# A change to a kernel

A Trainium2 kernel in Tile. Each change is traced through the code before it is run; then its result is given, and at the end why.

## The inputs

From the reference program:

~~~python
D_MODEL = 1024
BATCH = 1
SEQ = 512
DEPTH = 2
ROPE_THETA = 10000.0
QBLOCK = 128
NORM_EPS = 1e-6
NEG_INF = -1e30
MLA_HEADS = 8
MLA_Q_LORA = 384
MLA_KV_LORA = 256
MLA_NOPE = 64
MLA_ROPE = 32
MLA_V = 64
SWA_HEADS = 8
SWA_KV_HEADS = 2
SWA_HD = 64
SWA_WINDOW = 128
DIFF_HEADS = 4
DIFF_HD = 64
FOX_HEADS = 8
FOX_HD = 64
FORGET_BIAS_MEAN = 3.0
EVEN_WIDTH = MLA_HEADS * MLA_V + SWA_HEADS * SWA_HD
ODD_WIDTH = DIFF_HEADS * 2 * DIFF_HD + FOX_HEADS * FOX_HD
EVEN_SPLITS = [MLA_Q_LORA, MLA_KV_LORA, MLA_ROPE, SWA_HEADS * SWA_HD,
               SWA_KV_HEADS * SWA_HD, SWA_KV_HEADS * SWA_HD, EVEN_WIDTH]
ODD_SPLITS = [DIFF_HEADS * 2 * DIFF_HD, DIFF_HEADS * 2 * DIFF_HD, DIFF_HEADS * 2 * DIFF_HD,
              FOX_HEADS * FOX_HD, FOX_HEADS * FOX_HD, FOX_HEADS * FOX_HD, FOX_HEADS, ODD_WIDTH]
EVEN_IN = sum(EVEN_SPLITS)
ODD_IN = sum(ODD_SPLITS)
DEPTH_2 = 1
HEAD_DIM = D_MODEL // 16
NSA_HEADS = 6
NSA_KV_GROUPS = 2
CMP_BLOCK = 32
CMP_STRIDE = 16
def setup_inputs(seed=0):
    out = dict(first_inputs(seed))
    for name, value in second_inputs(seed + 1).items():
        if name != "x":
            out[name + "_2"] = value
    return out
def setup_inputs(seed=0):
    import zlib
    import numpy as np
    out = dict(_drawn_inputs(seed))
    spreads = {}
    factors = {'b_ada': 2.783,
     'g_pre': 4.689,
     'g_post': 5.957,
     'ev_q_norm': 8.0,
     'ev_kv_norm': 8.0,
     'ev_sinks': 8.0,
     'od_subln': 8.0,
     'cmp_pos_2': 8.0,
     'w_ck1_2': 4.346,
     'w_ck2_2': 4.326,
     'hg_norm_w_2': 5.814,
     'rel_bias_2': 4.435}
    for name, (base, spread) in spreads.items():
        noise = np.random.default_rng([zlib.crc32(name.encode()), seed]).standard_normal(out[name].shape)
        drawn = base * np.exp(spread * noise) if base else spread * noise
        out[name] = jnp.asarray(drawn.astype(out[name].dtype))
    for name, factor in factors.items():
        out[name] = (out[name] * factor).astype(out[name].dtype)
    return out
~~~

## The kernel

This version passes the check below. Parts that the changes do not touch are left out, as marked.

~~~python
import heapq
import math
from collections import deque
from contextlib import ExitStack
import numpy as np
import concourse.bass as bass
from concourse import mybir
F32 = mybir.dt.float32
F32R = mybir.dt.float32r
AF = mybir.ActivationFunctionType
ALU = mybir.AluOpType
AX = mybir.AxisListType
PSUM = bass.MemoryType.PSUM
T = 512
D = 1024
NEG = -1e30
class Kern:
    def __init__(self, ctx, tc, I, O):
        self.tc, self.nc, self.I, self.O = tc, tc.nc, I, O
        self.sb = ctx.enter_context(tc.tile_pool(name="sb", bufs=1))
# ... lines 21 to 42 left out
    def t(self, shape, tag, bufs=1, dt=F32):
        bufs = self.BUFS.get(tag, bufs)
        tag, bufs = self.ring(tag, bufs)
        self.n += 1
        return self.sb.tile(shape, dt, tag=tag, bufs=bufs, name=f"{tag}_{self.n}")
    def ring(self, tag, bufs):
        if tag not in self.RR or bufs == 1:
            return tag, bufs
        i = self.rr.get(tag, 0)
# ... lines 52 to 55 left out
        tag, bufs = self.ring(tag, self.PB[tag])
# ... lines 57 to 60 left out
    def load(self, name, shape, tag, bufs=1):
# ... lines 62 to 71 left out
    def split(self, hi, lo, src, eng="act"):
        if eng == "act":
            self.nc.scalar.copy(hi, src)
        elif eng == "pool":
# ... lines 76 to 79 left out
    def wload(self, src, tag=None):
# ... lines 81 to 88 left out
        with self.tc.high_priority(offset=self.WP):
# ... lines 90 to 94 left out
            eng = self.nc.gpsimd if self.wm[1] == "pool" else self.nc.vector
            eng.tensor_tensor(lo[:, :n], raw[:, :n], hi[:, :n].bitcast(F32), ALU.subtract)
# ... lines 97 to 139 left out
    def gemv_acc(self, acc, raw, k, eng="dve"):
        c = self.cond[:, k:k + 1]
        if eng == "pool":
# ... lines 143 to 189 left out
    HE = ('dve', 'dve')
    CP = 60
    LAG = 1
    def hgen(self, b, xb, rows=None):
# ... lines 194 to 198 left out
        for h in range(2):
            if rows is not None:
                s = slice(512 * h, 512 * h + 512)
                nc.vector.scalar_tensor_tensor(xr[:, s], xb[:, s], r, rows[0][:, s], ALU.mult, ALU.mult)
                eng = nc.gpsimd if self.HE[h] == "pool" else nc.vector
                eng.tensor_tensor(xr[:, s], xr[:, s], rows[1][:, s], ALU.add)
# ... lines 205 to 309 left out
    def softmax(self, blocks, smm, add, c, init=None):
# ... lines 311 to 317 left out
        for i, N in enumerate(blocks):
# ... lines 319 to 324 left out
            offs.append(off)
            off += N
        return P, offs, nm, s
    def normalise(self, P, offs, blocks, r):
        for i, N in enumerate(blocks):
            v = P[:, offs[i]:offs[i] + N]
            e = self.NE.get(self.phase, "appp")[i]
# ... lines 332 to 337 left out
    def transp(self, P, offs, kbs):
        hi = self.t([128, 1664], "pth", dt=F32R)
        lo = self.t([128, 1664], "ptl", dt=F32R)
        for i in range(4):
# ... lines 342 to 354 left out
            self.split(v(hi), v(lo), src, self.TH.get(self.phase, ("act",) * 4)[i])
# ... lines 356 to 382 left out
    def trickle(self):
        self.tcr += self.TR.get(self.phase, 0.0)
# ... lines 385 to 390 left out
    def pipe(self, gens, rate):
        active = []
        young = rate in self.YF
        def step(l):
            r = []
            for a in l:
                if next(a, self) is not self:
                    r.append(a)
# ... lines 399 to 414 left out
    def enter(self, phase):
        self.phase = phase
        self.wm = self.WM.get(phase, ("act", "dve"))
        self.WP = self.WPS.get(phase, 200)
# ... lines 419 to 425 left out
    def gates(self, ws, tag, early=0):
# ... lines 427 to 443 left out
        for i in range(early, n):
            self.fq.append(lambda i=i: chunk(i))
# ... lines 446 to 452 left out
        def soon(i, o):
            late.append((i, o))
# ... lines 455 to 542 left out
    def first_h(self, ws, gates):
        nc = self.nc
        x0 = []
        for b in range(4):
            xb = self.t([128, D], "P")
            nc.sync.dma_start(xb, self.xd[b])
            x0.append(xb)
# ... lines 550 to 566 left out
        for c in range(8):
# ... lines 568 to 572 left out
            xT.append(x)
# ... lines 574 to 590 left out
        self.wm = self.WM.get("first", self.wm)
        for i, ks in enumerate(((0, 1, 2), (3, 4, 5), (6, 7))):
            W3.append(self.wload(ws[i]))
# ... lines 594 to 615 left out
        for c in range(8):
# ... lines 617 to 619 left out
            eng = nc.gpsimd if c % 3 == 2 else nc.vector
            eng.tensor_tensor(lo, x, hi.bitcast(F32), ALU.subtract)
# ... lines 622 to 624 left out
        nc, I = self.nc, self.I
# ... lines 626 to 715 left out
    def mla_setup(self, cqn, ckn, kr, cosm, sinm):
        nc, I = self.nc, self.I
# ... lines 718 to 762 left out
        def values():
            LH, LL = S["LH"], S["LL"]
            hi, lo = self.wload(W[:, 768:1792])
            S["V"] = V = [self.t([128, 4, 4, 2, 64], "V", dt=F32R) for _ in range(2)]
            for b in range(4):
                ps = self.p("acc")
                for k in range(2):
                    s = slice(k * 512, (k + 1) * 512)
                    bs = slice(b * 128, (b + 1) * 128)
                    self.mm3(ps, (LH[:, 3 + k, bs], LL[:, 3 + k, bs]), (hi[:, s], lo[:, s]), k == 0, k == 1)
                for i in range(2):
                    v = ps[:, i * 256:i * 256 + 256].rearrange("p (h d) -> p h d", h=4)
                    self.split(V[i][:, b, :, 0, :], V[i][:, b, :, 1, :], v)
        def pair_qk(pr):
# ... lines 777 to 791 left out
            for ab, tl in enumerate((ta, tb)):
# ... lines 793 to 801 left out
                res.append([x[0:96] for x in tl])
            S[pr] = res
        S["pair"] = pair_qk
        self.fq.extend([lambda: latents((0, 1, 2)), lambda: latents((3, 4)), key_rotary, query_rotary, values, lambda: pair_qk(0)][:6 if self.MQ else 5])
# ... lines 806 to 865 left out
    def odd(self):
        nc, I = self.nc, self.I
# ... lines 868 to 920 left out
        def attn_diff(h):
# ... lines 922 to 925 left out
            for ab in range(2):
# ... lines 927 to 935 left out
                res.append((P, sm))
# ... lines 937 to 967 left out
        def proj_fox(pr):
# ... lines 969 to 971 left out
            for ab in range(2):
# ... lines 973 to 975 left out
                q2.append(x)
# ... lines 977 to 1010 left out
    def second(self):
        nc, I = self.nc, self.I
# ... lines 1013 to 1066 left out
        def cmp_hidden(nm):
# ... lines 1068 to 1086 left out
            if nm == "k":
                w2 = self.t([128, 128], "whi")
                nc.sync.dma_start(w2, I["w_c2"][:, 0:128])
# ... lines 1090 to 1092 left out
                self.mm(ps[:, 0:62], w2, x, True, True)
# ... lines 1094 to 1103 left out
        def compressed():
            w2 = self.t([128, 64], "graw")
            nc.sync.dma_start(w2, I["w_c2"][:, 128:192])
# ... lines 1107 to 1109 left out
            for i in range(2):
# ... lines 1111 to 1113 left out
                KCM.append(x)
            ps = self.p("acc")
            for g in range(2):
                self.mm(ps[0:31, 64 * g:64 * g + 64], hid["v"][:, 31 * g:31 * g + 31], w2, g == 0, g == 1)
# ... lines 1118 to 1121 left out
        self.fq.append(tables)
        for i, nm in enumerate("kv"):
            self.fq.append(lambda i=i, nm=nm: cmp_src(nm, W[:, i * 1024:(i + 1) * 1024]))
        for nm in "kv":
            self.fq.append(lambda nm=nm: cmp_hidden(nm))
        vb, vn = [], []
        def mk_vb():
            VB = self.t([128, 4, 4, 2, 64], "V", dt=F32R)
            vb.append(VB)
# ... lines 1131 to 1133 left out
        def mk_vn():
            VN = self.t([128, 2, 4, 2, 2, 64], "V", dt=F32R)
            vn.append(VN)
# ... lines 1137 to 1142 left out
        if self.VBF:
            self.fq.append(mk_vb)
# ... lines 1145 to 1157 left out
        if self.CF:
            self.fq.append(compressed)
        if self.VNF:
            self.fq.append(mk_vn)
# ... lines 1162 to 1271 left out
        nc, I = self.nc, self.I
# ... lines 1273 to 1319 left out
    def hgrn(self, ws, VG, outs):
        nc, I = self.nc, self.I
# ... lines 1322 to 1347 left out
        def head(p):
# ... lines 1349 to 1352 left out
            key = self.t([128, T], "qk")
# ... lines 1354 to 1358 left out
            nc.vector.tensor_tensor(key, L, pf, ALU.subtract)
            nc.scalar.activation(key, key, AF.Exp, bias=l1m[:, cp])
# ... lines 1361 to 1376 left out
            nc.gpsimd.tensor_tensor(K8, K8, key, ALU.mult)
# ... lines 1378 to 1407 left out
            k2 = key.rearrange("p (n t) -> p n t", t=2)
# ... lines 1409 to 1422 left out
            def factors(wd):
                v = lambda x: x.rearrange("p (n h t) -> p n h t", h=2, t=wd)
                cv, qv, kv = v(cs), v(q), v(key)
# ... lines 1426 to 1434 left out
                for ab, eng in ((0, nc.gpsimd), (1, nc.vector)):
# ... lines 1436 to 1438 left out
                    if wd == 64:
                        eng.tensor_tensor(z, x, y, ALU.mult)
                    else:
                        c = lambda a: a.rearrange("p (b n) t -> p b n t", b=4)
                        eng.tensor_tensor(z.rearrange("p b (n t) -> p b n t", t=wd), c(x), c(y), ALU.mult)
# ... lines 1444 to 1477 left out
    def tail(self, w, order, og):
        nc, I = self.nc, self.I
# ... lines 1480 to 1486 left out
        def first(b, ps):
# ... lines 1488 to 1492 left out
            vs.append((v, st))
# ... lines 1494 to 1505 left out
def build(tc, I, O, stage=3):
# ... lines 1507 to 1551 left out
        nc.vector.tensor_copy(K.tri, tr[:, 0:128])
        nc.vector.tensor_copy(K.mones, tr[:, 128:256])
        og = K.second()
        K.tail(I["w_out2"], K.TO, og)
    Plan(tc).pin()
class Plan:
    ENGINES = {"PE": 0, "DVE": 1, "Activation": 2, "Pool": 3, "SP": 4}
    LATENCY = (55, 35, 35, 35, 35)
    BYTES_PER_NS, DMA_LATENCY, LANES = 330.0, 1700.0, 8
    QUANTUM, QUIET = 3413.0, 0.6
    PATH = 0.13
    def __init__(self, tc):
        self.tc = tc
        skip = "BassTilePoolBoundary"
        self.ins = [x for x in tc.nc.cur_bb.bb.instructions if type(x).__name__ != skip]
        self.eng = [self.ENGINES[str(x.engine).split(".")[-1]] for x in self.ins]
        self.masks = {}
        self.acc = [[(w, *self.access(a.bass_ap)) for w, l in ((False, x.ins), (True, x.outs)) for a in l
                     if hasattr(getattr(getattr(a, "bass_ap", None), "tensor", None), "tag_meta")] for x in self.ins]
        self.cost = [self.duration(x, e) for x, e in zip(self.ins, self.eng)]
    def access(self, ap):
        t = ap.tensor
        n = 1
        for s in t.shape[1:]:
            n *= int(s)
        dims = [(int(s), int(c)) for s, c in ap.ap]
        off = int(ap.offset)
        dram = bass.MemoryType.DRAM in str(t.space)
        if dram:
            n *= int(t.shape[0])
            p0, p1 = 0, 1
        else:
            p0, off = divmod(off, n)
            s, c = dims.pop(0)
            p1 = p0 + (c if s else 1)
        key = n, off, tuple(dims)
        if key not in self.masks:
            at = np.array([off])
            for s, c in dims:
                if s:
                    at = (at[:, None] + np.arange(c) * s).ravel()
            m = np.zeros(n, bool)
            m[at[at < n]] = True
            self.masks[key] = m
        return t, p0, p1, self.masks[key]
    def duration(self, x, e):
        kind = type(x).__name__[4:]
        aps = lambda l: [a.bass_ap for a in l if getattr(a, "bass_ap", None) is not None]
        free = lambda ap: math.prod(int(c) for _, c in list(ap.ap)[1:])
        psum = lambda ap: bass.MemoryType.PSUM in str(getattr(ap.tensor, "space", ""))
        I, O = aps(x.ins), aps(x.outs)
        if e == 0:
            n, m = free(I[0]), free(I[1])
            w = 108 if m > 64 else 60
            if x.is_transpose:
                return 275, 112, 0
            if "float32r" in str(x.ins[0].dtype):
                n = max(n / 2.26, w if m > 32 else 50)
                return n + 163, n, n
            w = 2 * max(2 * n / 2.26, w if m > 32 else 30)
            return w + 163, w, 4 * n / 2.26 if n > 8 else 0
        if kind == "DMACopy":
            b = 4 * math.prod(int(c) for _, c in O[0].ap)
            return 0, 550 if b <= 140000 else 330, b
        if kind == "LoadActFuncSet":
            return 1283, 1283, 0
        n = max(free(a) for a in O + I)
        d = [(int(s), int(c)) for s, c in list(O[0].ap)[1:]]
        rough = n > 64 and (d[-1][0] != 1 or d[-1][1] <= 64 and len(d) > 2)
        if e == 2:
            t = 170 + 0.86 * n + (185 if len(O) > 1 else 0) + (22 if kind == "Activation" and not psum(I[0]) else 0)
            return t, t - 95, 0
        if e == 3:
            t = {"Memset": 200 + 0.3 * n, "TensorTensor": (185 + 2.2 * n) * (1.2 if rough else 1),
                 "TensorCopy": 190 + (1.8 if rough else 0.8) * n, "TensorScalarAffineSelect": 290}.get(kind, 290 + 0.76 * n)
            return t, t - 25, 0
        src = bool(I) and psum(I[0])
        wide = sum(free(a) == n for a in I) > 1 or n <= 8
        t = {"Memset": 60 + 0.8 * n, "Reciprocal": 155 + 6.2 * n, "CustomDveAnt": 230 + 1.04 * n, "CopyPredicated": 170 + 1.08 * n,
             "TensorCopy": 150 + (1.05 if src else 0.53) * n,
             "TensorScalarPtr": 150 + (1.1 if wide else 1.05 if src else 0.59) * n}.get(kind, (150 + 1.05 * n) * (1.22 if rough else 1))
        return t, max(t - 80, 120), 0
    def edges(self):
        hard, room, soft = set(), set(), set()
        past, bank, users, table = {}, {}, {}, None
# ... lines 1637 to 1650 stand in the diff
                    l[:] = [q for q in l if not (p0 <= q[2] and q[3] <= p1 and (m is q[4] or not (q[4] & ~m).any()))]
                l.append((i, w, p0, p1, m))
                bank[t.name] = i
                u = users.setdefault(t.name, (t, []))[1]
                if not u or u[-1] != i:
                    u.append(i)
        tags = {}
        for t, u in users.values():
# ... lines 1659 to 1665 stand in the diff
            for k, (t, u) in enumerate(l):
                if k:
                    soft.add((l[k - 1][1][0], u[0]))
                if len(slots) < l[0][0].tag_meta.bufs:
                    slots.append(u)
                    continue
                old = [s for s in range(len(slots)) if slots[s][-1] < u[0]] or range(len(slots))
                s = min(old, key=lambda s: slots[s][-1])
                last = {self.eng[v]: v for v in slots[s]}
                mine = set(u)
                room.update((v, f) for f in u if mine.isdisjoint(before.get(f, ())) for v in last.values())
                slots[s] = u
        room -= hard
        return hard, room, {e for e in soft - hard - room if e[0] != e[1]}
    def schedule(self, hard, room, soft):
        n = len(self.ins)
        after = [[] for _ in range(n)]
        need = [0] * n
        for s, kind in ((hard | room, 0), (soft, 1)):
            for a, b in sorted(s):
                after[a].append((b, kind))
                need[b] += 1
        path, left = [0.0] * n, list(need)
        order = [i for i in range(n) if not left[i]]
        for i in order:
            for j, _ in after[i]:
                left[j] -= 1
                if not left[j]:
                    order.append(j)
        for i in reversed(order):
# ... lines 1696 to 1702 stand in the diff
            if type(x).__name__ == "InstLoadActFuncSet":
                rank[i] = -2.0
        ready, start = [0.0] * n, [0.0] * n
        free = [0.0] * 5
        coming, here = [[] for _ in range(5)], [[] for _ in range(5)]
        for i in range(n):
            if not need[i]:
                heapq.heappush(coming[self.eng[i]], (0.0, i))
        bus, lanes = 0.0, deque([0.0] * self.LANES)
        work, slow, told = {}, {}, 0
        for _ in range(n):
            t, e = min((max(free[e], 0.0 if here[e] else coming[e][0][0]), e) for e in range(5) if here[e] or coming[e])
            while coming[e] and coming[e][0][0] <= t:
                i = heapq.heappop(coming[e])[1]
                heapq.heappush(here[e], (rank[i], i))
            i = heapq.heappop(here[e])[1]
            d, occ, act = self.cost[i]
            end = t + d
            if e == 0:
                q = int(t / self.QUANTUM)
                while told < q:
                    slow[told + 1] = work.get(told, 0.0) < self.QUIET * self.QUANTUM
                    told += 1
                share = min(1.0, act / occ)
                if slow.get(q):
                    occ *= 2
                end = t + occ + 163
                a = t
                while a < t + occ:
                    q = int(a / self.QUANTUM)
                    b = min(t + occ, (q + 1) * self.QUANTUM)
                    if b <= a:
                        break
                    work[q] = work.get(q, 0.0) + (b - a) * share
                    a = b
            elif e == 4:
                t = max(t, lanes.popleft())
                bus = max(t + occ, bus) + act / self.BYTES_PER_NS
                end = bus + self.DMA_LATENCY
                lanes.append(end)
# ... lines 1743 to 1749 stand in the diff
                    heapq.heappush(coming[f], (ready[j], j))
        return start
    def pin(self):
        hard, room, soft = self.edges()
        start = self.schedule(hard, room, soft)
        order = sorted(range(len(self.ins)), key=lambda i: start[i])
        for e in range(5):
            mine = [i for i in order if self.eng[i] == e]
            soft.update(zip(mine, mine[1:]))
        info = mybir.DependencyInfo(mybir.DependencyClass.NoSync, mybir.DependencyReason.DATA)
        for a, b in sorted((room | soft) - hard):
            self.tc.add_manual_dep(self.ins[b], self.ins[a].name, info, reason="order of issue")
def _pack(w, k=None):
    k = w.shape[0] // 128 if k is None else k
    n = w.shape[1]
    return np.ascontiguousarray(w.reshape(k, 128, n).transpose(1, 0, 2).reshape(128, k * n))
def _cols(v):
    return np.ascontiguousarray(v.reshape(-1, 128).T)
def _wout(w):
    parts = []
    for h in range(2):
        for fp in range(4):
            parts.append(_pack(w[fp * 256:(fp + 1) * 256, h * 512:(h + 1) * 512]))
    return np.concatenate(parts, axis=1)
def _rope(dim):
    inv = (np.float32(1.0) / (np.float32(10000.0) ** (np.arange(0, dim, 2, dtype=np.float32) / np.float32(dim)))).astype(np.float32)
    ang = np.arange(T, dtype=np.float32)[:, None] * inv[None, :]
    return np.cos(ang).astype(np.float32), np.sin(ang).astype(np.float32)
def consts():
    c = {}
    c["ident"] = np.eye(128, dtype=np.float32)
    i = np.arange(128)
    cm = np.zeros((128, 512), np.float32)
    cm[:, 384:] = np.where(i[None, :] <= i[:, None], 0.0, NEG)
    c["cm"] = cm
    swm = np.concatenate([np.where(i[None, :] > i[:, None], 0.0, NEG), np.where(i[None, :] <= i[:, None], 0.0, NEG)], axis=1).astype(np.float32)
    c["ut"] = np.concatenate([np.triu(np.ones((128, 128))), np.ones((128, 384))], axis=1).astype(np.float32)
    c["cst_2"] = np.concatenate([-np.tril(np.ones((128, 128))), -np.ones((128, 128)), np.triu(np.ones((128, 128)), 1),
                                 np.kron(np.eye(2), np.ones((64, 64)))], axis=1).astype(np.float32)
    hr = np.broadcast_to((np.arange(T) % 128 != 0).astype(np.float32), (128, T))
    hm = np.zeros((128, 8, 128), np.float32)
    s_, t_ = i[:, None], i[None, :]
    hm[:, 0] = (s_ <= t_) & (s_ // 2 == t_ // 2)
    for li, w in enumerate((2, 4, 8, 16, 32, 64)):
        hm[:, 1 + li] = (s_ // (2 * w) == t_ // (2 * w)) & ((s_ // w) % 2 == 0) & ((t_ // w) % 2 == 1)
    c["hmask0"], c["hmask1"] = np.ascontiguousarray(hm[:, :4]), np.concatenate([hm[:, 4:].reshape(128, 512), hr], axis=1)
    rm = np.ones((128, 1), np.float32)
    rm[:31] = 0
    c["rowmask"] = rm
    def onehot(r):
        n = np.maximum(r, 0)
        large = 16 + (np.log(np.maximum(n, 1).astype(np.float32) / np.float32(16)) / np.float32(math.log(8.0)) * np.float32(16)).astype(np.int32)
        b = np.where(n < 16, n, np.clip(large, 0, 31))
        b = np.where(r < 0, 32, b)
        return (np.arange(33)[:, None] == b[None, :]).astype(np.float32)
    ph, m = np.meshgrid(np.arange(16), np.arange(64), indexing="ij")
    c["onehot"] = np.concatenate([onehot(511 - np.arange(640)), onehot((16 * (31 - m) - 31 + ph).reshape(-1))], axis=1)
    co, si = _rope(64)
    c["rope64"] = np.ascontiguousarray(np.stack([np.tile(co.T, (4, 1)), np.concatenate([-si.T, si.T, -si.T, si.T], axis=0)], axis=1))
    co, si = _rope(32)
    cosm = np.concatenate([co, co], 1).reshape(4, 128, 32).transpose(1, 0, 2).reshape(128, 128)
    sinm = np.concatenate([-si, si], 1).reshape(4, 128, 32).transpose(1, 0, 2).reshape(128, 128)
    c["cst_ev"] = np.concatenate([swm, cosm, sinm], axis=1)
    return c
def prep(inp):
    a = {k: np.asarray(v) for k, v in inp.items()}
    r = consts()
    r["x"] = a["x"].reshape(512, 1024)
    r["c"] = _cols(a["c"].reshape(1024))
    r["w_ada"] = a["w_ada"]
    r["gpre"] = np.concatenate([_cols(a["g_pre"][0]), _cols(a["g_pre"][1])], axis=1)
    r["bada"] = np.concatenate([_cols(a["b_ada"][l, p * 1024:(p + 1) * 1024]) for l in range(2) for p in range(2)], axis=1)
    r["b_gate"] = np.ascontiguousarray(a["b_ada"][:, 2048:])
    r["g_post"] = a["g_post"]
    W = a["ev_w_in"][0]
    cols = lambda *rs: np.concatenate([W[:, s:e] for s, e in rs], axis=1)
    parts = [_pack(cols((0, 384), (1312, 1440))), _pack(cols((384, 672))), _pack(cols((1184, 1312)))]
    parts += [_pack(cols((672 + 128 * i, 800 + 128 * i))) for i in range(4)]
    parts += [_pack(cols((1440 + 128 * i, 1568 + 128 * i))) for i in range(8)]
    r["w_ev"] = np.concatenate(parts, axis=1)
    uq = a["ev_w_uq"][0].reshape(384, 8, 96)
    ukv = a["ev_w_ukv"][0].reshape(256, 8, 128)
    parts = [_pack(uq[:, :, 64:].reshape(384, 256)), _pack(ukv[:, :, 64:].reshape(256, 512))]
    for p in range(4):
        parts += [_pack(uq[:, 2 * p:2 * p + 2, :64].reshape(384, 128)), _pack(ukv[:, 2 * p:2 * p + 2, :64].reshape(256, 128))]
    r["w_mla"] = np.concatenate(parts, axis=1)
    r["mla_norm"] = np.concatenate([_cols(a["ev_q_norm"][0]), _cols(a["ev_kv_norm"][0])], axis=1)
    r["ev_sinks"] = a["ev_sinks"]
    r["w_out0"] = _wout(a["ev_w_out"][0])
    W = a["od_w_in"][0]
    parts = [_pack(cols((1024, 1280), (3072, 3080))), _pack(cols((1280, 1536)))]
    for h in range(4):
        parts += [_pack(cols((128 * h, 128 * h + 128))), _pack(cols((512 + 128 * h, 640 + 128 * h)))]
    parts += [_pack(cols((2560, 2816))), _pack(cols((2816, 3072)))]
# ... lines 1844 to 1875 left out
def kernel(**inputs):
# ... lines 1877 to 1881 left out
    arrays, I = {}, {}
    for name, a in arrs.items():
        arrays[f"in_{name}_dram"] = a
        I[name] = nc.dram_tensor(f"in_{name}_dram", a.shape, mybir.dt.from_np(a.dtype), kind="ExternalInput").ap()
    O = {"out": nc.dram_tensor("out_0_dram", (T, D), F32, kind="ExternalOutput").ap()}
# ... lines 1887 to 1890 left out
~~~

## The check

Each version is built for the chip and then run in the instruction-level simulator with its race detector on. The run must end, and the outputs must be finite and agree with the reference within bounds. A version can fail by a data race, a semaphore race, a deadlock, NaN or inf, wrong values, a read of memory that it has not written, or a refusal by the build. The simulator fills memory that was never written with NaN and refuses most reads of bytes that still belong to an earlier tile. Tile gives a tile its slot at its first write; tiles of one tag take their slots in the order in which the code first writes them, while other ready work may be reordered; a deadlock over slots is found when the kernel is built.

## Change 1, to the kernel above

~~~diff
--- before.py
+++ after.py
@@ -1637,14 +1637,16 @@
         for i, x in enumerate(self.ins):
             if self.eng[i] == 2:
                 if type(x).__name__ == "InstLoadActFuncSet" and table is not None:
-                    hard.add((table, i))
+                    soft.add((table, i))
                 table = i
             for w, t, p0, p1, m in self.acc[i]:
                 for j, w2, q0, q1, m2 in past.get(t.name, ()):
                     if (w or w2) and j != i and p0 < q1 and q0 < p1 and (m is m2 or (m & m2).any()):
-                        hard.add((j, i))
+                        same = self.eng[j] == self.eng[i]
+                        (soft if same and (not w2 or self.eng[i] == 0) else hard).add((j, i))
                 if bass.MemoryType.PSUM in str(t.space) and bank.get(t.name, i) != i:
-                    hard.add((bank[t.name], i))
+                    j = bank[t.name]
+                    (soft if self.eng[j] == self.eng[i] else hard).add((j, i))
             for w, t, p0, p1, m in self.acc[i]:
                 l = past.setdefault(t.name, [])
                 if w:
@@ -1659,7 +1661,7 @@
             soft.update((u[0], v) for v in u[1:])
             tags.setdefault(t.tag, []).append((t, u))
         before = {}
-        for a, b in hard:
+        for a, b in hard | soft:
             before.setdefault(b, []).append(a)
         for l in tags.values():
             slots = []
@@ -1696,7 +1698,7 @@
             d, occ, act = self.cost[i]
             if self.eng[i] == 4:
                 d = act / self.BYTES_PER_NS + self.DMA_LATENCY + occ
-            path[i] = max([d] + [path[j] + (occ if self.eng[j] == self.eng[i] else d + 35) for j, k in after[i] if not k])
+            path[i] = max([d] + [path[j] + (occ if k else d + 35) for j, k in after[i]])
         top = max(path)
         rank = [i / n * (1 - self.PATH) - self.PATH * path[i] / top for i in range(n)]
         for i, x in enumerate(self.ins):
@@ -1743,7 +1745,7 @@
             start[i], free[e] = t, t + occ
             for j, kind in after[i]:
                 f = self.eng[j]
-                r = t if kind else t + occ if f == e and e != 4 else end + self.LATENCY[f]
+                r = t if kind else end + self.LATENCY[f]
                 ready[j] = max(ready[j], r)
                 need[j] -= 1
                 if not need[j]:
~~~

### Trace

1. The diff, hunk by hunk. All hunks lie in the host-side class `Plan`; no engine instruction, tile, shape or operand is added or removed.
- Hunk 1a: the edge from the previous ScalarE instruction to an `InstLoadActFuncSet` moves from `hard` to `soft`.
- Hunk 1b: an overlapping pair moves to `soft` when both are on the same engine and either the earlier one is a read or the engine is PE. This touches every SBUF, PSUM and DRAM tile with `tag_meta`.
- Hunk 1c: consecutive accessors of one PSUM tile move to `soft` when they are on the same engine.
- Hunk 2: `before` is built from `hard | soft`. It decides which users of a tile get `room` edges, in every pool tag.
- Hunk 3: `path` also counts soft edges.
- Hunk 4: the modelled `ready` time changes for same-engine kind-0 edges on engines 0 to 3 and for the edges now soft.

2. What the sets do. `pin` ends with `for a, b in sorted((room | soft) - hard)` and `add_manual_dep` with `DependencyClass.NoSync`. Hard edges are never emitted; Tile tracks read and write dependencies from the tile accesses and writes the semaphores itself. Moving an edge from `hard` to `soft` therefore adds a NoSync ordering edge. Does that edge displace a needed wait? It is added beside the tracked dependency and only states an order. Every moved pair joins two instructions of one engine in program direction, `j < i`.

3. Hunk 1b by case. A same-engine read-after-write on DVE, ACT, Pool or SP has `w2` true and engine not 0, so it stays `hard`. The Trainium skill, page "VectorE: DVE Perf Modes", warns that such a pair needs a semaphore; these pairs are emitted no differently. Write-after-read goes soft, as does any PE pair, for example the `k == 0`, `k == 1` calls of `mm3` into one `"acc"` tile. A DMA store followed by a DMA load into the same SBUF bytes also goes soft. The tracked dependency on the tile remains, because nothing in `Plan` removes one.

4. Can the emitted edges contradict a data order? `schedule` counts `need` over `hard | room` and `soft`, and releases an instruction only when `need[j]` reaches 0. Every edge keeps `start[j] >= start[i]`: for a soft edge `r = t`, for the others `r = end + LATENCY`. The union of `hard` and `soft` at the end of the access loop holds the same pairs as before, so the graph loses no edge there.

5. Ties in `order`. The sort by `start[i]` is stable, so equal starts keep program order. On engines 0 to 3, `free[e] = t + occ` with positive `occ` separates two starts: instruction a at t = 1000 with occ 120 makes j ready at 1000, but j starts at 1120 or later. On SP, `t = max(t, lanes.popleft())` only raises t, and occ is 330 or 550 for a DMA. The per-engine chain `zip(mine, mine[1:])` thus follows the pick order. Soft and room edges across engines point forward in `start`, so the pinned graph has no cycle among instructions.

6. Accumulation order in PSUM. For `ps` in `values`, matmuls m0, m1, … overlap and give soft edges m0→m1 and onward; hunk 1c also chains `bank[t.name]`. In `compressed`, g = 0 writes columns 0:64 and g = 1 writes 64:128 of one tile; the bank edge g0→g1 is now soft, still obeyed by `need`, and now emitted too. The Trainium skill, page "PSUM — Partial Sum Buffer", states that matmuls start and complete in program order, so the flag sequence per tile is kept. PE-to-ACT reads such as `self.split(..., v)` stay `hard`.

7. Hunk 2, the one place where edges vanish. A user f gets room edges only if `mine.isdisjoint(before.get(f, ()))`. Just above stands `soft.update((u[0], v) for v in u[1:])`. With `before` built from `hard | soft`, every user after `u[0]` now has `u[0]` among its predecessors, so only `u[0]` keeps room edges (and only if it has no predecessor in `mine`; it is the first in program order, and the edges so far point forward, so it has none).

8. Run by hand on tile B reusing the slot of tile A, bufs 1. A has last users a1 on ACT and a2 on PE. B has independent writers b0 and b1, like the four `split` calls into `hi` in `transp`. Before: room held (a1,b0), (a2,b0), (a1,b1), (a2,b1), plus soft (b0,b1). After: room holds (a1,b0), (a2,b0) and soft (b0,b1). The chain a→b0→b1 still orders b1 after A's users in the model and in the pinned edges. Does b1 write the slot while A is still read? The slot is granted by Tile at the first write, after A's release, and the waits for it are Tile's; room edges were NoSync before as well, so no completion wait goes with them.

9. Slot deadlock under the new order. The room edges of `u[0]` are computed from program indices and `slots`, neither of which changed. The first tile of a tag fills `slots` while `len(slots) < bufs`; a middle one takes the slot whose last user is earliest; the last does likewise. Soft `(l[k - 1][1][0], u[0])` keeps first writes of a tag in order. So in any schedule, tile k's first write follows the last user on each engine of one earlier tile. Within an engine, `last` keeps the highest program index; an earlier user of the same tile on that engine with no edge to it could be reordered later. That gap does not come from the diff, yet a new order could expose it. The sort of `l` and parts of `tags` handling near lines 1659 to 1665 are not fully printed, nor the pool sizes.

10. Hunk 1a. A table load stays after the preceding ScalarE instruction through a soft edge. Is an activation kept after its load? No printed edge runs load→next activation; the load has `rank[i] = -2.0` and is ready at the predecessor's start, earlier than before (t instead of t + occ), and ACT is busy until t + occ anyway. It is picked first at that moment, exactly as before. Activations that precede the predecessor in program order are not tied to the load in either version; whether such loads exist at this stage is not shown.

11. Hunk 3. `for j, k in after[i]` runs over `reversed(order)`, a topological order that already includes soft successors, so `path[j]` is set before use. Only priorities move. A cross-engine soft edge adds `occ`, which affects timing estimates alone.

12. Values. No arithmetic, operand or flag changes, and the order of each tile's overlapping writes is kept, so results match the passing version.

13. Forecast. No certain fault appears. The possible one is a build-time slot deadlock from the new order (step 9). The riskiest change is the loss of room edges for later writers of a reused slot; `soft.update((u[0], v) for v in u[1:])` together with the room edges on `u[0]` closes it. The version is expected to pass.

Verdict before the run: it passes the check (chance of passing: 82 in 100).

### Result

The version deadlocked.

~~~text
DeadlockException: Deadlock detected!
Tile tmpr3_1517_7384 (needed by I-7385, InstTensorTensor from kernel.py::1429) is waiting for a slot of tag 'tmpr3' of pool 'sb' (bufs=1); all of that tag's slots are held by tmpr3_1509_7342.
If the tiles on a line above must be live at the same time, raise bufs= for their tag or give some of them another tag.
  line 1889, in kernel: with _tile.TileContext(nc) as tc:
~~~

## Trying a fix

Step 9 names the gap: `last` keeps one user per engine. Tile tmpr3_1517_7384, first written by I-7385, likely got pinned ahead of an unkept user of tmpr3_1509_7342, which holds the only slot (bufs=1). Hunks 3 and 4 shifted the order; every old user needs a room edge.

~~~diff
--- before.py
+++ after.py
@@ -1674,7 +1674,6 @@
                 old = [s for s in range(len(slots)) if slots[s][-1] < u[0]] or range(len(slots))
                 s = min(old, key=lambda s: slots[s][-1])
-                last = {self.eng[v]: v for v in slots[s]}
                 mine = set(u)
-                room.update((v, f) for f in u if mine.isdisjoint(before.get(f, ())) for v in last.values())
+                room.update((v, f) for f in u if mine.isdisjoint(before.get(f, ())) for v in slots[s])
                 slots[s] = u
         room -= hard
~~~

Every access of the tile that leaves a slot now precedes the first write of its successor, so two unrelated reads on one engine can no longer swap around it. The edges are NoSync and take no space. New risk: an extra edge may close a cycle where lifetimes cross, though such tiles could not share a slot anyway. A second fault, in the order of table loads or in a wait, could still show. Chance of passing: 84 in 100.

The patched version passed the check.

The run confirms that keeping every old user in `room` removes the deadlock; it does not identify the overlooked user, and the patched version was not run on a chip. Line 1429 is left out, and no printed line names the tag `tmpr3`, so the users of the tile cannot be read off. The patch cures the fault and gives up no hunk. "every old user needs a room edge" is too strong: a path through other edges can supply the order, so some added edges are redundant. No hunk was tested alone, so the run does not show that it was hunks 3 and 4 that shifted the order; hunks 1 and 2 also change the edges from which the order is computed.

## Why change 1 failed

A tile's slot is released only after all its accessors, a rule of Tile's, so the next first write must follow each of them, whichever engine runs it. Two reads of one SBUF tile on one engine get no edge from the access loop (`w or w2` is false), so program order alone does not tell which comes last. `last` kept only the program-last user on each engine, so `room` did not hold the next first write behind the others. The same gap stood before the change, but the order that the planner then computed did not expose it.

On a chip. The build stops while the instructions are being ordered, so no program exists and nothing reaches a chip.

The trace in hindsight. Step 9 named the fault: "an earlier user of the same tile on that engine with no edge to it could be reordered later". Step 13 kept it as the possible fault, but ranked another risk above it and forecast a pass. Step 9 also called the lines near 1659 to 1665 not fully printed; they stand in the diff, and no sort of `l` is among them.

Step 11's "affects timing estimates alone" is false: priorities and estimates together give the order, and `pin` fixes that order, so one inversion can deadlock the build.

Step 5's "no cycle among instructions" left out the slot wait, which runs from every old user to the next tile's first write. Step 8 looked only at tile A's last users, one per engine, which hides the gap; two readers on one engine expose it.

Step 13 closed on "the room edges on `u[0]`", which covered only `last.values()`. Its named risk, the lost edges for later writers, lost no order: the patched version still leaves those writers to the soft edge from `u[0]`.

To carry over. When a change moves the priorities or timing of a planner that pins per-engine issue order, check that the first write into a reused slot is ordered after every user of the old tile, not just the program-last one per engine. Test it with two unordered readers on one engine and bufs=1.
